# A change to a kernel

A Trainium2 kernel in Tile. Each change is traced through the code before it is run; then its result is given, and at the end why.

## The inputs

From the reference program:

~~~python
D_MODEL = 1024
BATCH = 1
SEQ = 256
DEPTH = 2
CONV_WIDTH = D_MODEL // 2
CONV_HEADS = 8
CONV_K = 3
POOL_WIDTH = D_MODEL // 2
POOL_WINDOWS = (2, 4, 8, 16)
POOL_GROUPS = len(POOL_WINDOWS)
POOL_GROUP_DIM = POOL_WIDTH // POOL_GROUPS
MIX_WIDTH = CONV_WIDTH + POOL_WIDTH
IN_COLS = 4 * CONV_WIDTH + 2 * POOL_WIDTH
NORM_EPS = 1e-6
N_MIXERS = 4
HEAD_DIM = 64
Q_BLOCK = 128
D_FF = 2816
EPS = 1e-6
NEG = -1e30
FORCE = 1e9
NSA_HQ = 16
NSA_HKV = 4
CMP_BLOCK = 32
CMP_STRIDE = 16
CMP_HIDDEN = 256
SEL_BLOCK = 64
SEL_TOPK = 16
NSA_WINDOW = 512
NSA_IN = NSA_HQ * HEAD_DIM + 6 * NSA_HKV * HEAD_DIM + 3 * NSA_HQ
DIFF_H = 8
DIFF_IN = 3 * DIFF_H * 2 * HEAD_DIM
GDN_H = 8
GDN_DK = 128
GDN_DV = 128
GDN_CONV = 4
GDN_CHUNK = 64
GDN_QKV = GDN_H * (2 * GDN_DK + GDN_DV)
GDN_IN = GDN_QKV + 2 * GDN_H + GDN_H * GDN_DV
SWA_HQ = 16
SWA_HKV = 4
SWA_WINDOW = 128
SWA_IN = (SWA_HQ + 2 * SWA_HKV) * HEAD_DIM
f32 = jnp.float32
_drawn_inputs = setup_inputs
def setup_inputs(seed=0):
    out = dict(first_inputs(seed))
    for name, value in second_inputs(seed + 1).items():
        if name != "x":
            out[name + "_2"] = value
    return out
def setup_inputs(seed=0):
    import zlib
    import numpy as np
    out = dict(_drawn_inputs(seed))
    spreads = {}
    factors = {'g_post': 2.785,
     'ffn1_norm_2': 5.364,
     'mix_norm_2': 3.338,
     'ffn2_norm_2': 6.351,
     'nsa_q_norm_2': 8.0,
     'nsa_k_norm_2': 8.0,
     'nsa_cmp_pos_2': 8.0,
     'diff_q_norm_2': 5.885,
     'diff_k_norm_2': 7.162,
     'diff_subln_2': 7.621}
    for name, (base, spread) in spreads.items():
        noise = np.random.default_rng([zlib.crc32(name.encode()), seed]).standard_normal(out[name].shape)
        drawn = base * np.exp(spread * noise) if base else spread * noise
        out[name] = __import__('jax').numpy.asarray(drawn.astype(out[name].dtype))
    for name, factor in factors.items():
        out[name] = (out[name] * factor).astype(out[name].dtype)
    return out
~~~

## The kernel

This version passes the check below. Parts that the changes do not touch are left out, as marked.

~~~python
import math
from contextlib import ExitStack
import numpy as np
import concourse.bass as bass
import concourse.tile as tile
from concourse import mybir
from concourse._compat import with_exitstack
F32 = mybir.dt.float32
F32R = mybir.dt.float32r
I32 = mybir.dt.int32
AF = mybir.ActivationFunctionType
ALU = mybir.AluOpType
AX = mybir.AxisListType
T = 256
# ... lines 15 to 17 left out
NFF = DFF // 128
EPS = 1e-6
NEG = -1e30
CLAMP = -1e29
WIN = (2, 4, 8, 16)
NCMP = 15
CB = 32
NSLOPE = [2.0 ** (-8.0 * i / 16) for i in range(1, 17)]
DSLOPE = [2.0 ** (-8.0 * i / 8) for i in range(1, 9)]
LAM_INIT = 0.8 - 0.6 * math.exp(-0.3)
RING_RAW, RING_HI, RING_LO = 4, 3, 3
# ... lines 29 to 34 stand in the diff
          ("win", 10): [(1, 0, 1)], ("wout", 0): [(1, 1, 0)], ("wout", 1): [(1, 2, 0)], ("wout", 2): [(1, 3, 0)],
          ("gap", 0): [(1, 4, 1), (1, 5, 1), (1, 6, 1), (1, 7, 1)]}
ADA_PE = [(l, j) for v in ADA_AT.values() for l, j, pe in v if pe]
URG = 300
RS_A, RS_B, RS_C = 0.3755206278511626, -3.334403276049452, 4.9973733441164345
class Layout:
    def __init__(self):
        self.cols = {}
        self.n = 0
    def add(self, name, n):
        self.cols[name] = (self.n, n)
        self.n += n
CL = Layout()
for _n, _w in (("ident", 128), ("ones", 128), ("nbias", 384),
               ("cbias", 30), ("valid", 2), ("invalid", 2), ("corr", 64), ("nsl", 32), ("nsl4", 32), ("invs", 16), ("invd", 32)):
    CL.add(_n, _w)
PL = Layout()
for _n, _w in (("g_pre", 16), ("b_ada", 48), ("g_post", 16), ("ccol", 8), ("w_conv", 24), ("pool_scale", 8),
               ("ffn1", 16), ("mix", 16), ("ffn2", 16), ("kn0", 1), ("kn12", 2), ("qn", 1), ("dqn", 1), ("dkn", 1), ("subln", 1), ("pos", 32),
# ... lines 54 to 56 left out
def weave(prep, post):
    hi, lo = prep
    n, m = len(lo), len(post)
    out = list(hi)
    i = j = 0
    while i < n or j < m:
        if j < m and (i >= n or j * n <= i * m):
            out.append(post[j])
            j += 1
        else:
            out.append(lo[i])
            i += 1
    return out
class Stream:
    def __init__(self, nc, pool):
        self.nc, self.pool = nc, pool
        self.src, self.raw, self.hl, self.done = [], [], [], []
# ... lines 74 to 76 left out
    def add(self, ap, cols, split=True):
        self.src.append((ap, cols, split))
        self.raw.append(None)
        self.hl.append(None)
        self.done.append(False)
        return len(self.src) - 1
    def pump(self):
        while self.nd < len(self.src) and (self.nd < RING_RAW or self.done[self.nd - RING_RAW]):
            i = self.nd
            ap, cols, _ = self.src[i]
            t = self.pool.tile([128, CW], F32, tag="raw", name=f"raw{i}", bufs=RING_RAW)
# ... lines 88 to 90 left out
            for dst, a in self.sides.get(i, ()):
# ... lines 92 to 95 left out
    def ahead(self, i, n):
        while n and i + 1 < len(self.src):
            i += 1
            n -= self.src[i][2]
        return i
    def prep(self, upto):
        nc = self.nc
        hi, lo = [], []
        while self.npd <= min(upto, len(self.src) - 1):
# ... lines 105 to 109 left out
            def alloc(i=i):
                h = self.pool.tile([128, CW], F32R, tag="hi", name=f"hi{i}", bufs=RING_HI)
                l = self.pool.tile([128, CW], F32R, tag="lo", name=f"lo{i}", bufs=RING_LO)
                self.hl[i] = (h, l)
            npiece = 2 if cols >= 512 else 1
            w = cols // npiece
            for p in range(npiece):
                def fh(i=i, p=p, w=w, alloc=alloc):
                    if p == 0:
                        alloc()
                    sl = slice(p * w, (p + 1) * w)
# ... lines 121 to 131 left out
def body(ctx: ExitStack, tc, d, out, stop=99):
    nc = tc.nc
    V, A, PE = nc.vector, nc.scalar, nc.tensor
    sb = ctx.enter_context(tc.tile_pool(name="sb", bufs=1))
    ps = ctx.enter_context(tc.tile_pool(name="ps", bufs=1, space=bass.MemoryType.PSUM))
    st = Stream(nc, sb)
    def mm(o, lhsT, rhs, start, stop):
        PE.matmul(o, lhsT, rhs, start=start, stop=stop, skip_group_check=True)
    def mm3(o, wh, wl, ah, al, start, stop):
        mm(o, wh, ah, start, False)
        mm(o, wh, al, False, False)
        mm(o, wl, ah, False, stop)
    def t512(name, dt=F32):
        return sb.tile([128, 512], dt, tag="t512", name=name, bufs=8)
    def t256(name):
        return sb.tile([128, 256], F32, tag="t256", name=name, bufs=4)
    def tiny(name, n):
        return sb.tile([128, 64], F32, tag="tiny", name=name, bufs=12)[:, :n]
    def pmm(name):
        return ps.tile([128, 512], F32, tag="mm", name=name, bufs=4)
    def p_s(name):
        return ps.tile([128, 512], F32, tag="s", name=name, bufs=2)
    def p_pt(name):
        return ps.tile([128, 512], F32, tag="pt", name=name, bufs=1)
    def p_o(name):
        return ps.tile([128, 512], F32, tag="o", name=name, bufs=1)
    cst = sb.tile([128, CL.n], F32, name="cst")
    par = sb.tile([128, PL.n], F32, name="par")
    x = sb.tile([128, KD, T], F32, name="x")
    xh = sb.tile([128, KD, T], F32R, name="xh")
    xl = sb.tile([128, KD, T], F32R, name="xl")
    S2 = sb.tile([128, 512], F32, name="S2")
    rB = sb.tile([128, T], F32, name="rB")
    def C(name):
        o, n = CL.cols[name]
        return cst[:, o:o + n]
    def P(name):
        o, n = PL.cols[name]
        return par[:, o:o + n]
    regA = sb.tile([128, NFF * T], F32, tag="regA", name="regA0")
# ... lines 172 to 175 left out
    regB = sb.tile([128, NFF * T], F32R, tag="regB", name="regB0")
    yh, yl = regB[:, 0:2048], regB[:, 2048:4096]
    crow = [t512("crow") for i in range(2)]
# ... lines 179 to 184 left out
    sid = {}
    def add(key, ap, cols, split=True):
        sid[key] = st.add(ap, cols, split)
# ... lines 188 to 190 left out
    for nm, lo, hi in (("win", NKM, 12), ("wout", 0, 4), ("gap", 0, 1)):
        for j in range(lo, hi):
            if nm != "gap":
                add((nm, 0, j), d[nm][0, j], 2048)
# ... lines 195 to 197 left out
            for l, i, pe in ADA_AT.get((nm, j), ()):
# ... lines 199 to 205 left out
    def add_ffn(n):
        for j in range(NFF):
            add(("fin", n, j), d["fin"][n, j], 2048)
        for j in range(4):
            for q, (k0, k1) in enumerate(FK):
# ... lines 211 to 213 left out
    for nm in ("kc", "vc"):
        add((nm,), d["n_" + nm], 2048)
    for nm in ("nk", "w1", "nq0", "w1b", "nv", "gt", "nq1"):
        if nm[:2] == "w1":
            o = 2 * (nm == "w1b")
            for i in range(o, o + 2):
                add(("w1", i), d["n_w1"][i], 2048, False)
        elif nm == "gt":
            add(("gt",), d["n_gt"], 8 * 128)
        else:
            for i in range(2):
                add((nm, i), d[nm][i], 2048)
    for i in range(4):
# ... lines 227 to 237 stand in the diff
    st.sides[sid["wk", 1]] = [(cst[:, NC0:], d["cst"][:, NC0:])]
    st.sides[sid["wk", 3]] = [(par[:, NP0:], d["par"][:, NP0:])]
    st.sides[sid["wk", 5]] = [(wpool, d["wpool"])]
    st.pump()
    state = {"pend": [], "done": False}
    LA = 2
    def run(quanta, pre=(), bg=()):
        for f in pre:
            f()
        n, m, e = len(quanta), len(bg), 0
        for i, q in enumerate(quanta):
# ... lines 249 to 260 left out
    def in_order(on):
        if on:
            state["man"] = tc.manual_schedule(engines=MAN)
            state["man"].__enter__()
        elif state.get("man"):
            state.pop("man").__exit__(None, None, None)
    def step(key, quanta, post, pre=(), extra_bg=(), keep=False):
        i = sid[key] if key is not None else None
        preps = st.prep(st.ahead(i, LA)) if i is not None else ([], [])
        pend = list(state["pend"])
        extra_bg = [urgent(f) for f in extra_bg]
        run(quanta, pre, weave(preps, pend + list(extra_bg)))
        state["pend"] = list(post)
    def pair_quanta(pt, key, ah, al, ks, koff=0, first=True, last=True, order="j", per=4):
        seq = []
        if order == "j":
            seq = [(j, k) for j in range(2) for k in ks]
        else:
            seq = [(j, k) for k in ks for j in range(2)]
        out = []
        for a in range(0, len(seq), per):
            def f(a=a):
                h, l = st.hl[sid[key]]
                for n in range(a, min(a + per, len(seq))):
                    j, k = seq[n]
                    w = slice(k * 256 + j * 128, k * 256 + (j + 1) * 128)
                    if order == "j":
                        s_ = first and k == ks[0]
                    else:
                        s_ = first and n == 0
                    mm3(pt[:, j * 256:(j + 1) * 256], h[:, w], l[:, w], ah(k + koff), al(k + koff),
                        s_, last and k == ks[-1])
            out.append(f)
# ... lines 294 to 296 left out
    def rsqrt(y, v, scratch):
        a, b = scratch
        V.tensor_scalar(y.bitcast(I32), v.bitcast(I32), -0.5, float(0x5F3759DF), op0=ALU.mult, op1=ALU.add)
        V.tensor_tensor(a, y, y, op=ALU.mult)
        V.tensor_tensor(b, a, v, op=ALU.mult)
        V.scalar_tensor_tensor(a, b, RS_B, b, op0=ALU.add, op1=ALU.mult)
        V.scalar_tensor_tensor(y, a, RS_C, y, op0=ALU.add, op1=ALU.mult)
        V.tensor_tensor(a, y, y, op=ALU.mult)
        V.scalar_tensor_tensor(b, a, -0.5 * RS_A ** 3, v, op0=ALU.mult, op1=ALU.mult)
        V.scalar_tensor_tensor(y, b, 1.5 * RS_A, y, op0=ALU.add, op1=ALU.mult)
    tok = {}
    def stats(halves, given=None):
        cell = {"p": given}
        def a():
            p = p_s("ssq")
            n = 0
            for t_ in range(2):
                for hf in range(halves):
                    mm(p[:, t_:t_ + 1], S2[:, hf * 256 + t_ * 128:hf * 256 + (t_ + 1) * 128], C("ones")[:, 0:1],
# ... lines 316 to 318 left out
        def b():
            v = tiny("vx", 2)
            V.tensor_scalar(v, cell["p"][:, 0:2], 1.0 / D, EPS, op0=ALU.mult, op1=ALU.add)
            y = tiny("rx", 2)
# ... lines 323 to 325 left out
                V.tensor_scalar(dg[:, t_ * 128:(t_ + 1) * 128], C("ident"), y[:, t_:t_ + 1], None, op0=ALU.mult)
# ... lines 327 to 342 left out
    def squares(j):
        def c():
# ... lines 345 to 347 left out
            else:
                sq = t512("sq")
# ... lines 350 to 357 left out
    G1 = sb.tile([128, 2, 8], F32, name="G1")
# ... lines 359 to 377 left out
        def f():
            r = st.raw[sid["ada", l, j]]
            for i in range(2):
                V.tensor_tensor_reduce(out=scr, in0=r[:, i * 1024:(i + 1) * 1024], in1=cact, scale=1.0, scalar=0.0,
                                       op0=ALU.mult, op1=ALU.add, accum_out=mod[:, l, 2 * j + i:2 * j + i + 1])
            st.finish(sid["ada", l, j])
            ada_fin(l, j, mod[:, l, 2 * j:2 * j + 2])
        return f
    def make_h(l, k):
        def f():
            t_ = t256("hx")
            V.scalar_tensor_tensor(t_, x[:, k, :], G1[:, l, k:k + 1], rB, op0=ALU.mult, op1=ALU.mult)
            A.activation(xh[:, k, :], t_, AF.Identity, bias=SH[:, l, k:k + 1])
            V.scalar_tensor_tensor(xl[:, k, :], t_, SH[:, l, k:k + 1], xh[:, k, :].bitcast(F32),
                                   op0=ALU.add, op1=ALU.subtract)
        return f
    pp = [sb.tile([128, 384], F32, name=f"pp{i}", tag="P", bufs=5)[:, 0:16 + T] for i in range(2)]
# ... lines 395 to 402 left out
    def post_pool(pt, l, g):
        cell = {}
        def a():
# ... lines 406 to 413 left out
            s_ = 1
# ... lines 415 to 436 left out
    def post_uc(pt, l, j):
# ... lines 438 to 441 left out
        def b():
            w = P("w_conv")[:, (l * 4 + j) * 3:(l * 4 + j) * 3 + 3]
            c1, c2, c3 = t256("c1"), t256("c2"), sb.tile([128, 384], F32, tag="PT", name="cv", bufs=3)[:, 0:256]
# ... lines 445 to 461 left out
    def post_y(pv, half):
        def a():
            if half == 0:
                ycell["ss"] = tiny("ssy", 4)
            for t_ in range(2):
                q = 2 * half + t_
                sq = t512("sq")
# ... lines 469 to 477 left out
    def norm_y():
        ss, v = ycell["ss"], ycell["v"]
# ... lines 480 to 483 left out
        for t_ in range(2):
            V.tensor_scalar(dg[:, t_ * 128:(t_ + 1) * 128], C("ident"), y[:, t_:t_ + 1], None, op0=ALU.mult)
# ... lines 486 to 498 left out
    def sq_pe(j):
        def a():
            sq = t512("sq")
# ... lines 502 to 509 left out
    def y_quanta(pv, l, m):
        half, part = m % 2, 1 - m // 2
        seq = [(t_, i) for t_ in range(2) for i in range(4)]
        if m < 3:
            seq = [(t_, i) for i in range(4) for t_ in range(2)]
        out_ = []
        for a0 in range(0, 8, 2):
            def f(a0=a0):
                h, lo = st.hl[sid["wout", l, m]]
                for t_, i in seq[a0:a0 + 2]:
                    k = part * 4 + i
                    tsl = slice(k * 256 + t_ * 128, k * 256 + (t_ + 1) * 128)
                    w = slice(i * 512, (i + 1) * 512)
                    mm(pv[t_], yh[:, tsl], h[:, w], k == 4, False)
                    mm(pv[t_], yl[:, tsl], h[:, w], False, False)
                    mm(pv[t_], yh[:, tsl], lo[:, w], False, k == 3)
# ... lines 526 to 529 left out
        def f():
            r = st.raw[sid["ada", l, j]]
            p = cell["p"] = bank("ad")
            for k in range(8):
                g = k % 3
                mm(p[g * 32:(g + 1) * 32, 0:256], cst_c[:, k, :], r[:, k * 256:(k + 1) * 256], k < 3, k > 4)
            t_ = cell["t"] = t256("adr")
            A.copy(t_[0:96], p[0:96, 0:256])
            st.finish(sid["ada", l, j])
# ... lines 539 to 562 left out
            def f(i=i):
                h, l = st.hl[sid["wk", k]]
                for j in range(2):
                    w = slice(i * 256 + j * 128, i * 256 + (j + 1) * 128)
                    mm3(kpt[i][:, j * 256:(j + 1) * 256], h[:, w], l[:, w], X_H(k), X_L(k), k == 0 and j == 0, k == 7)
# ... lines 568 to 573 left out
    for l in range(2):
# ... lines 575 to 590 left out
        for j in range(NKM if l == 0 else 0, 12):
            key = ("win", l, j)
# ... lines 593 to 631 left out
    def boundary():
        pend = state["pend"]
        cut = len(pend) - 3
        state["pend"] = []
        return pend[:cut], pend[cut:]
# ... lines 637 to 700 left out
        for t_ in range(2):
# ... lines 702 to 709 left out
    def tok_quanta(pv, key, half, ahead=False):
        seq = [(t_, i) for t_ in range(2) for i in range(4)]
# ... lines 712 to 715 left out
            def f(a0=a0):
                h, l = st.hl[sid[key]]
                for t_, i in seq[a0:a0 + 2]:
                    k = half * 4 + i
                    tsl = slice(t_ * 128, (t_ + 1) * 128)
                    w = slice(i * 512, (i + 1) * 512)
                    mm(pv[t_], xh[:, k, tsl], h[:, w], k == 0, False)
                    mm(pv[t_], xl[:, k, tsl], h[:, w], False, False)
                    mm(pv[t_], xh[:, k, tsl], l[:, w], False, k == 7)
# ... lines 725 to 746 left out
            def f():
                p = p_pt(nm + "T")
                for j in range(2):
                    for t_ in range(2):
                        PE.transpose(p[:, j * 256 + t_ * 128:j * 256 + (t_ + 1) * 128],
                                     cell["qn"][t_][:, (2 * n + j) * 128:(2 * n + j + 1) * 128], C("ident"))
                dst[n](p)
            return f
        return [a, b, c, e(0), e(1)]
    def tr_unit(u, eng=None):
        def f():
            p = p_pt("PT")
            for i in range(3):
                PE.transpose(p[:, i * 128:(i + 1) * 128], u["s"][:, i * 128:(i + 1) * 128], C("ident"))
            s_ = sb.tile([128, 384], F32, tag="PT", name="PTs", bufs=3)
            A.copy(s_, p[:, 0:384])
            u["pt"] = s_
        return f
    def pipeline(units, lag_x=1, lag_t=2, lag_v=3):
        n = len(units)
        slots = []
        for s_ in range(n + lag_v):
# ... lines 769 to 779 left out
    def post_res(pt, j, gnext):
        def a():
            xx = x[:, 2 * j:2 * j + 2, :].rearrange("p k t -> p (k t)")
            V.tensor_tensor(xx, pt, xx, op=ALU.add)
        return [a] + post_x(j, gnext)
    def out_proj(key, oh, ol, gnext, plan, rest):
        O_H = lambda k: oh[:, k * 256:(k + 1) * 256]
        O_L = lambda k: ol[:, k * 256:(k + 1) * 256]
        pts = [pmm(f"op{i}") for i in range(3)]
        pq = lambda i, ks, first, last, per=4: pair_quanta(pts[i], (key, i), O_H, O_L, ks, first=first, last=last,
                                                           order="k", per=per)
        pend = list(state["pend"])
        state["pend"] = []
        for n, (ks, bg) in enumerate(plan):
            qs = [q for i in range(3) for q in pq(i, ks, n == 0, False, 2)]
# ... lines 795 to 802 left out
        pt = pmm("op3")
        step((key, 3), pair_quanta(pt, (key, 3), O_H, O_L, range(8), order="j"), post_res(pt, 3, gnext))
        state["pend"] = state["pend"] + stats(2)
    def nsa():
        ra = sb.tile([128, NFF * T], F32, tag="regA", name="nsaA")
        rb = sb.tile([128, NFF * T], F32R, tag="regB", name="nsaB")
        oh, ol = rb[:, 0:2048], rb[:, 2048:4096]
# ... lines 810 to 812 left out
        vv = ra[:, 4104:5128]
# ... lines 814 to 822 left out
        def init():
# ... lines 824 to 830 left out
        def post_c(pt, pi):
            def a():
                rv = rB[:, None, :]
                lo = c2[pi][0:64].rearrange("p (a b) t -> p a b t", b=2)
                hi = c2[pi][64:128].rearrange("p (a b) t -> p a b t", b=2)
# ... lines 836 to 888 left out
        def ktilde_a():
# ... lines 890 to 892 left out
            kk = sb.tile([128, 128], F32, tag="ge", name="kk", bufs=3)
            V.tensor_copy(kk[:, 0:60], p[:, 0:60])
            sq = sb.tile([128, 128], F32, tag="ge", name="ksq", bufs=3)
# ... lines 896 to 903 left out
        def ktilde_b():
# ... lines 905 to 909 left out
            for n_ in range(2):
                pa = slice(n_ * 64, n_ * 64 + 64)
                hd = lambda t_: t_[pa].rearrange("p (i n c) -> p n i c", i=2, n=2)[:, n_]
                V.scalar_tensor_tensor(ksel[pa, :, 0:15], hd(cell["kk"]), gk0[pa], hd(y), op0=ALU.mult, op1=ALU.mult)
        pre, late = boundary()
        pt = pmm("kc")
        step(("kc",), pair_quanta(pt, ("kc",), X_H, X_L, range(8), order="k"), late + [init] + post_c(pt, 0), pre=pre)
        pt = pmm("vc")
        step(("vc",), pair_quanta(pt, ("vc",), X_H, X_L, range(8)), post_c(pt, 1) + [fill_kcp(0), fill_kcp(1)])
        def k_dst(b):
            def f(p):
                o = ksel[:, :, 16:272] if b == 0 else kwin
                A.activation(o, two(p), AF.Copy, scale=gq[:, b:b + 1])
# ... lines 923 to 925 left out
        def group(key, post, ahead=False, bg0=(), bg1=()):
            pv = [pmm(key + "0"), pmm(key + "1")]
            step((key, 0), tok_quanta(pv, (key, 0), 0, ahead), [], extra_bg=bg0)
            step((key, 1), tok_quanta(pv, (key, 1), 1), post(pv), extra_bg=bg1)
        def post_v(pv):
            def f():
                for t_ in range(2):
                    A.activation(vv[:, t_ * 512:(t_ + 1) * 512], pv[t_], AF.Copy, scale=tok["r"][:, t_:t_ + 1])
            return [f]
# ... lines 935 to 958 left out
        obank = {}
        def gate_view(g, b):
            return gts.rearrange("p (t kv g b) -> p t kv g b", t=2, kv=4, g=4)[:, :, :, g, b]
        def cmp_units(g):
            u = {}
            def b(us):
                s_ = sb.tile([128, 128], F32, tag="ge", name="sc", bufs=3)[:, 0:120].rearrange(
# ... lines 966 to 969 left out
            def b1():
                s8 = u["s8"]
                mx = tiny("cmx", 8)
# ... lines 973 to 978 left out
            def b2():
# ... lines 980 to 984 left out
                rc = tiny("crc", 8)
# ... lines 986 to 991 left out
            def c():
# ... lines 993 to 995 left out
                s_ = sb.tile([128, 384], F32, tag="PT", name="PCs", bufs=3)
# ... lines 997 to 1002 left out
        def pair_unit(g, i, b, cmp_b):
            us = [{}, {}]
            slopes = [NSLOPE[(2 * i + n) * 4 + g] for n in range(2)]
            W = (slice(0, 128), slice(128, 384))
            c0 = 16 if b == 0 else 0
            WS = ((0, 128 + c0), (128 + c0, 384 + 2 * c0))
            kk = ksel if b == 0 else kwin
            qo = i * 256
            def S():
                for u in us:
                    u["p"] = p_s("S")
                for t_, (s0, s1) in enumerate(WS):
                    for n, u in enumerate(us):
                        pa = slice(n * 64, n * 64 + 64)
                        mm(u["p"][:, s0:s1], qhat[g][pa, qo + t_ * 128:qo + (t_ + 1) * 128],
                           kk[pa, i, 0:s1 - s0], True, True)
            def M():
                mx = tiny("mx", 4)
                nb = C("nbias")
# ... lines 1022 to 1028 left out
                for n, u in enumerate(us):
                    u["s"] = sb.tile([128, 384], F32, tag="P", name="P", bufs=5)
                    for t_, w in enumerate(W):
                        ws = slice(WS[t_][0] + c0, WS[t_][1])
                        V.tensor_tensor_reduce(out=u["s"][:, w], in0=u["p"][:, ws], in1=nb[:, w], scale=1.0,
                                               scalar=-3e38, op0=ALU.add, op1=ALU.max,
                                               accum_out=mx[:, 2 * n + t_:2 * n + t_ + 1])
                nm_ = tiny("nm", 4)
# ... lines 1037 to 1039 left out
            def X():
                l = tiny("l", 4)
                for n, u in enumerate(us):
                    for t_, w in enumerate(W):
                        q = 2 * n + t_
                        A.activation(u["s"][:, w], u["s"][:, w], AF.Exp, bias=us[0]["nm"][:, q:q + 1],
                                     scale=slopes[n], accum_out=l[:, q:q + 1])
                us[0]["l"] = l
            def G():
                rc = tiny("rc", 4)
                V.reciprocal(rc, us[0]["l"])
                rv = rc.rearrange("p (n t) -> p n t", n=2)
                gv = gts.rearrange("p (t kv g b) -> p kv t g b", t=2, kv=4, g=4)[:, 2 * i:2 * i + 2, :, g, 1 + b]
                V.tensor_tensor(rv, rv, gv, op=ALU.mult)
                for n, u in enumerate(us):
                    for t_, w in enumerate(W):
                        V.tensor_scalar(u["s"][:, w], u["s"][:, w], rc[:, 2 * n + t_:2 * n + t_ + 1], None, op0=ALU.mult)
            def Tr():
                for u in us:
                    tr_unit(u)()
            def Av():
                if i == 0 and b == 0:
                    obank[g] = p_o("O")
                o = obank[g]
                vo = b * 256 + i * 128
                for kb in range(2):
                    for n, u in enumerate(us):
                        mm(o[n * 64:(n + 1) * 64, i * 256 + kb * 128:(i + 1) * 256],
                           vv[:, kb * 512 + vo + n * 64:kb * 512 + vo + (n + 1) * 64],
                           u["pt"][:, 0:256] if kb == 0 else u["pt"][:, 256:384],
                           i == 0 and b == 0 and kb == 0, kb == 1)
            return {"S": S, "M": M, "X": X, "G": G, "T": Tr, "V": Av}
        def evac(g):
            def f():
                w = slice(g * 512, (g + 1) * 512)
                A.copy(oh[:, w], obank[g])
                V.tensor_tensor(ol[:, w], obank[g], oh[:, w].bitcast(F32), op=ALU.subtract)
# ... lines 1077 to 1079 left out
        slots = pipeline(units, 1, 1, 2)
        seq = {g: [] for g in range(4)}
        mark = {}
        for s_, sl in enumerate(slots):
            g, r = s_ // 4, s_ % 4
            lst = seq[min(g, 3)]
            lst += sl
            if g < 4 and r == 1:
                lst.append(cmps[g][1])
            elif g < 4 and r == 2:
                lst += [cmps[g][2], cmps[g][3]]
            if r == 1 and g >= 1:
                lst += [cmps[g - 1][4], evac(g - 1)]
                mark.setdefault(g, len(lst))
        group("nq1", lambda pv: norm_tok(pv, C("invs")[:, 8:16], [q_dst(2), q_dst(3)], "nq1"),
              bg0=seq[0][:len(seq[0]) // 2], bg1=seq[0][len(seq[0]) // 2:])
        pend_, state["pend"] = state["pend"], []
        run([], (), weave(([], pend_), seq[1]))
        cut = mark[3]
        out_proj("no", oh, ol, P("ffn2")[:, 0:8],
                 [([0, 1], seq[2]), ([2, 3], seq[3][:cut]), ([4, 5], seq[3][cut:])], [6, 7])
# ... lines 1101 to 1103 left out
    ffn(1, P("ffn1")[:, 8:16])
    if stop == 4:
        return dump()
    ffn(2, P("mix")[:, 8:16])
    if stop == 5:
        return dump()
    def diff():
        ra = sb.tile([128, NFF * T], F32, tag="regA", name="difA")
        rb = sb.tile([128, NFF * T], F32R, tag="regB", name="difB")
        oh, ol = rb[:, 0:2048], rb[:, 2048:4096]
        vv = ra[:, 0:2048]
        hat = [ra[:, 2048 + (g % 3) * 1024:2048 + (g % 3 + 1) * 1024] for g in range(4)]
        gk = sb.tile([128, 1], F32, name="gk")
        nlam = sb.tile([128, 1], F32, name="nlam")
        gsub = sb.tile([128, 1], F32, name="gsub")
        def init():
            V.tensor_scalar(gk, P("dkn"), P("dqn"), 0.125, op0=ALU.mult, op1=ALU.mult)
            lm = P("lam").rearrange("p (a b c) -> p a b c", a=2, b=2)
            pr = t256("lamp")[:, 0:128].rearrange("p (a c) -> p a c", a=2)
            V.tensor_tensor(pr, lm[:, :, 0], lm[:, :, 1], op=ALU.mult)
            ls = tiny("ls", 2)
            V.tensor_reduce(ls, pr, axis=AX.X, op=ALU.add)
            A.activation(ls, ls, AF.Exp)
# ... lines 1127 to 1251 stand in the diff
    return np.asarray(v, np.float32).reshape(-1, 128).T
def _pack(w, cols):
    k = w.shape[0] // 128
    w = w[:, np.asarray(cols).reshape(-1)].reshape(k, 128, -1, 256)
    return np.ascontiguousarray(w.transpose(2, 1, 0, 3)).reshape(-1, 128, k * 256)
def _pack_rows(w, width):
    k = w.shape[0] // 128
    per = 2048 // width
    w = w.reshape(k // per, per, 128, width).transpose(0, 2, 1, 3)
    return np.ascontiguousarray(w).reshape(k // per, 128, per * width)
def _consts():
    c = {}
    c["ident"] = np.eye(128)
# ... lines 1265 to 1271 left out
    iv[:, 0:4] = np.repeat(1.0 / np.array(DSLOPE), 2).reshape(4, 4)
    c["invd"] = np.tile(iv.reshape(-1), (128, 1))
    nb = np.zeros((128, 384))
    for t0, c0, n in ((0, 0, 128), (128, 128, 256)):
        dist = (p[:, None] + t0) - np.arange(n)[None, :]
        nb[:, c0:c0 + n] = np.where(dist >= 0, -dist, NEG)
    c["nbias"] = nb
# ... lines 1279 to 1286 left out
def _layout(inp):
    f = lambda n: np.asarray(inp[n], np.float32)
    r = {}
    r["x"] = np.ascontiguousarray(f("x")[0].T.reshape(8, 128, T).transpose(1, 0, 2))
# ... lines 1291 to 1293 left out
    p["ccol"] = f("c").reshape(8, 128).T
# ... lines 1295 to 1297 left out
    p["w_conv"] = np.concatenate([w.T.reshape(4, 128, 3).transpose(1, 0, 2).reshape(128, 12) for w in f("w_conv")], 1)
    p["pool_scale"] = np.concatenate([_tiles(v) for v in f("pool_scale")], 1)
    for k, n in (("ffn1", "ffn1_norm_2"), ("mix", "mix_norm_2"), ("ffn2", "ffn2_norm_2")):
# ... lines 1301 to 1322 left out
    for j in range(4):
        cols.append(np.concatenate([blk(j * 128), blk(1024 + j * 128)]))
        cols.append(np.concatenate([blk(512 + j * 128), blk(1536 + j * 128)]))
    r["win"] = np.stack([_pack(w, cols) for w in f("w_in")])
    seq4 = [np.arange(j * 256, (j + 1) * 256) for j in range(4)]
    wk = f("w_in")[0][:, np.concatenate(cols[:NKM])]
    r["wk"] = np.ascontiguousarray(wk.reshape(8, 128, NKM * 256).transpose(1, 0, 2))
    r["wout"] = np.stack([np.stack([_pack_rows(w[r0:r0 + 512, h0:h0 + 512], 512)[0] for r0 in (512, 0) for h0 in (0, 512)])
# ... lines 1331 to 1334 left out
    r["fin"] = np.stack([_pack(fi[n % 2][n // 2], fcols) for n in range(4)])
    r["fout"] = np.stack([_pack(fo[n % 2][n // 2], seq4) for n in range(4)])
    w = f("nsa_w_in_2")[0]
    for nm, o in (("kc", 1024), ("vc", 1280)):
        r["n_" + nm] = _pack(w, [np.arange(o, o + 256)])[0]
    r["nv"] = _pack_rows(np.concatenate([w[:, 1792:2048], w[:, 2304:2560]], 1), 512)
    r["nk"] = _pack_rows(np.concatenate([w[:, 1536:1792], w[:, 2048:2304]], 1), 512)
    gt = np.zeros((8, 128, 128), np.float32)
    gt[:, :, 0:48] = w[:, 2560:2608].reshape(8, 128, 48)
    r["n_gt"] = np.ascontiguousarray(gt.transpose(1, 0, 2)).reshape(128, 1024)
    hcols = [np.concatenate([np.arange((kv * 4 + g) * 64, (kv * 4 + g + 1) * 64) for kv in range(4)]) for g in range(4)]
    for i in range(2):
        r[f"nq{i}"] = _pack_rows(w[:, np.concatenate(hcols[2 * i:2 * i + 2])], 512)
    w1 = f("nsa_cmp_w1_2")[0]
    w1 = [_pack_rows(w1[i], 256) for i in range(2)]
    r["n_w1"] = np.stack([w1[i % 2][i // 2] for i in range(4)])
    r["n_out"] = _pack(f("nsa_w_out_2")[0][np.concatenate(hcols)], seq4)
    w = f("diff_w_in_2")[0]
    r["d_v"] = np.concatenate([_pack_rows(w[:, 2048 + i * 512:2048 + (i + 1) * 512], 512) for i in range(2)])
# ... lines 1354 to 1360 stand in the diff
    import concourse.tile as _tile
    from concourse.bass_utils import run_bass_kernel_spmd as _run
    nc = _bacc.Bacc("TRN2", target_bir_lowering=False, num_devices=1)
    arrays, d = {}, {}
    for name, a in _layout(inputs).items():
        key = f"in_{name}_dram"
        arrays[key] = a
        d[name] = nc.dram_tensor(key, a.shape, mybir.dt.from_np(a.dtype), kind="ExternalInput").ap()
    out = nc.dram_tensor("out_0_dram", (128, KD, T), F32, kind="ExternalOutput").ap()
    with _tile.TileContext(nc) as tc:
        body(tc, d, out)
    r = _run(nc, [arrays], core_ids=[0])
    o = r.results[0]["out_0_dram"]
    return np.ascontiguousarray(o.transpose(1, 0, 2).reshape(D, T).T)[None]
~~~

## The check

Each version is built for the chip and then run in the instruction-level simulator with its race detector on. The run must end, and the outputs must be finite and agree with the reference within bounds. A version can fail by a data race, a semaphore race, a deadlock, NaN or inf, wrong values, a read of memory that it has not written, or a refusal by the build. The simulator fills memory that was never written with NaN and refuses most reads of bytes that still belong to an earlier tile. Tile gives a tile its slot at its first write; tiles of one tag take their slots in the order in which the code first writes them, while other ready work may be reordered; a deadlock over slots is found when the kernel is built.

## Change 1, to the kernel above

~~~diff
--- before.py
+++ after.py
@@ -29,6 +29,10 @@
 CW = 2048
 NKM = 6
 GAP_WIN = 2
+DORD = (("dqk", 0), ("dv", 0), ("dqk", 1), ("dqk", 2), ("dqk", 3), ("dv", 1))
+DSEQ = ("S0", "M0", "S1", "X0", "M1", "G0", "X1", "T0", "V0", "G1", "T1", "V1", "N1", "N2", "N3", "O")
+DOFF = {"norm": (0, 1, 2, 4, 5), "S0": 6, "M0": 6, "S1": 7, "X0": 7, "M1": 7, "G0": 8, "X1": 8, "T0": 9, "G1": 9, "V0": 10,
+        "T1": 10, "V1": 11, "N1": 11, "N2": 12, "N3": 12, "O": 14}
 ET = mybir.EngineType
 MAN = {ET.PE, ET.DVE, ET.Activation}
 ADA_AT = {("win", 6): [(0, 8, 1)], ("win", 7): [(0, 9, 1)], ("win", 8): [(0, 10, 1)], ("win", 9): [(0, 11, 1)],
@@ -227,11 +231,12 @@
         add(("no", i), d["n_out"][i], 2048)
     add_ffn(1)
     add_ffn(2)
-    for i in range(4):
-        add(("dv", i), d["d_v"][i], 2048)
-    for g in range(4):
+    for nm, g in DORD:
         for i in range(2):
-            add(("dqk", g, i), d["d_qk"][g, i], 2048)
+            if nm == "dv":
+                add(("dv", 2 * g + i), d["d_v"][2 * g + i], 2048)
+            else:
+                add(("dqk", g, i), d["d_qk"][g, i], 2048)
     for i in range(4):
         add(("do", i), d["d_out"][i], 2048)
     add_ffn(3)
@@ -1127,125 +1132,194 @@
             V.tensor_tensor(nlam, ls[:, 1:2], ls[:, 0:1], op=ALU.subtract)
             V.tensor_scalar(nlam, nlam, -LAM_INIT, None, op0=ALU.add)
             V.tensor_scalar(gsub, P("subln"), 1.0 - LAM_INIT, None, op0=ALU.mult)
-        pre, late = boundary()
+        W = (slice(0, 128), slice(128, 384))
         def post_v(pv, vh):
             def f():
                 for t_ in range(2):
                     A.activation(vv[:, t_ * 1024 + vh * 512:t_ * 1024 + (vh + 1) * 512], pv[t_], AF.Copy,
                                  scale=tok["r"][:, t_:t_ + 1])
             return f
-        for vh in range(2):
-            pv = [pmm("dv0"), pmm("dv1")]
-            step(("dv", 2 * vh), tok_quanta(pv, ("dv", 2 * vh), 0, vh == 0), late if vh == 0 else [],
-                 pre=pre if vh == 0 else ())
-            step(("dv", 2 * vh + 1), tok_quanta(pv, ("dv", 2 * vh + 1), 1),
-                 ([init] if vh == 0 else []) + [post_v(pv, vh)])
-        obank = {}
         def qk_dst(g):
             return [lambda p: A.copy(hat[g][:, 0:512], p),
                     lambda p: A.activation(hat[g][:, 512:1024], p, AF.Copy, scale=gk)]
-        W = (slice(0, 128), slice(128, 384))
-        def head(h):
-            us = [{}, {}]
-            slope = DSLOPE[h]
-            c3 = {}
-            def S():
-                ht, o = hat[h // 2], (h % 2) * 256
-                for u in us:
-                    u["p"] = p_s("S")
-                for t_, w in enumerate(W):
-                    for n, u in enumerate(us):
-                        pa = slice(n * 64, n * 64 + 64)
-                        mm(u["p"][:, w], ht[pa, o + t_ * 128:o + (t_ + 1) * 128],
-                           ht[pa, 512 + o:512 + o + (t_ + 1) * 128], True, True)
-            def M():
-                mx = tiny("mx", 4)
-                nb = C("nbias")
-                for n, u in enumerate(us):
-                    u["s"] = sb.tile([128, 384], F32, tag="P", name="P", bufs=5)
+        def heads(i):
+            c = {"s": [None, None]}
+            def S(n):
+                def f():
+                    ps_ = [p_s("S"), p_s("S")]
                     for t_, w in enumerate(W):
-                        V.tensor_tensor_reduce(out=u["s"][:, w], in0=u["p"][:, w], in1=nb[:, w], scale=1.0,
-                                               scalar=-3e38, op0=ALU.add, op1=ALU.max,
-                                               accum_out=mx[:, 2 * n + t_:2 * n + t_ + 1])
-                nm_ = tiny("nm", 4)
-                V.tensor_scalar(nm_, mx, -slope, None, op0=ALU.mult)
-                c3["nm"] = nm_
-            def X():
-                l = tiny("l", 4)
-                for n, u in enumerate(us):
+                        for u in range(2):
+                            pa = slice(u * 64, u * 64 + 64)
+                            mm(ps_[u][:, w], hat[i][pa, n * 256 + t_ * 128:n * 256 + (t_ + 1) * 128],
+                               hat[i][pa, 512 + n * 256:512 + n * 256 + (t_ + 1) * 128], True, True)
+                    c["p", n] = ps_
+                return f
+            def M(n):
+                def f():
+                    if n == 0:
+                        c["mx"], c["nm"], c["l"] = tiny("mx", 8), tiny("nm", 8), tiny("l", 8)
+                    c["s"][n] = []
+                    for u in range(2):
+                        t = sb.tile([128, 384], F32, tag="P", name="P", bufs=5)
+                        c["s"][n].append(t)
+                        for t_, w in enumerate(W):
+                            q = n * 4 + u * 2 + t_
+                            V.tensor_tensor_reduce(out=t[:, w], in0=c["p", n][u][:, w], in1=C("nbias")[:, w], scale=1.0,
+                                                   scalar=-3e38, op0=ALU.add, op1=ALU.max, accum_out=c["mx"][:, q:q + 1])
+                    w = slice(n * 4, n * 4 + 4)
+                    V.tensor_scalar(c["nm"][:, w], c["mx"][:, w], -DSLOPE[2 * i + n], None, op0=ALU.mult)
+                return f
+            def X(n):
+                def f():
+                    for u in range(2):
+                        for t_, w in enumerate(W):
+                            q = n * 4 + u * 2 + t_
+                            A.activation(c["s"][n][u][:, w], c["s"][n][u][:, w], AF.Exp, bias=c["nm"][:, q:q + 1],
+                                         scale=DSLOPE[2 * i + n], accum_out=c["l"][:, q:q + 1])
+                return f
+            def G(n):
+                def f():
+                    if n == 0:
+                        c["rc"], c["ra"] = tiny("rc", 8), tiny("rat", 4)
+                    w = slice(n * 4, n * 4 + 4)
+                    V.reciprocal(c["rc"][:, w], c["l"][:, w])
+                    ra = c["ra"][:, n * 2:n * 2 + 2]
+                    V.scalar_tensor_tensor(ra, c["l"][:, n * 4:n * 4 + 2], nlam, c["rc"][:, n * 4 + 2:n * 4 + 4],
+                                           op0=ALU.mult, op1=ALU.mult)
+                    s0, s1 = c["s"][n]
                     for t_, w in enumerate(W):
-                        q = 2 * n + t_
-                        A.activation(u["s"][:, w], u["s"][:, w], AF.Exp, bias=c3["nm"][:, q:q + 1], scale=slope,
-                                     accum_out=l[:, q:q + 1])
-                c3["l"] = l
-            def G():
-                rc = tiny("rc", 4)
-                V.reciprocal(rc, c3["l"])
-                V.tensor_scalar(rc[:, 2:4], rc[:, 2:4], nlam, None, op0=ALU.mult)
-                s0, s1 = us[0]["s"], us[1]["s"]
-                for t_, w in enumerate(W):
-                    V.tensor_scalar(s0[:, w], s0[:, w], rc[:, t_:t_ + 1], None, op0=ALU.mult)
-                    V.scalar_tensor_tensor(s0[:, w], s1[:, w], rc[:, 2 + t_:3 + t_], s0[:, w],
-                                           op0=ALU.mult, op1=ALU.add)
-            def Av():
-                p = p_o("dO")
-                v = lambda kb: vv[:, kb * 1024 + h * 128:kb * 1024 + (h + 1) * 128]
-                pt_ = us[0]["pt"]
-                mm(p[:, 0:128], pt_[:, 0:128], v(0), True, True)
-                mm(p[:, 128:256], pt_[:, 128:256], v(0), False, False)
-                mm(p[:, 128:256], pt_[:, 256:384], v(1), False, True)
-                o = t256("dOs")
-                A.copy(o, p[:, 0:256])
-                c3["o"] = o
-            def N():
-                o = c3["o"]
-                v, y = tiny("sv", 2), tiny("sy", 2)
-                sq = t256("dsq")
-                for t_ in range(2):
-                    w = slice(t_ * 128, (t_ + 1) * 128)
-                    V.tensor_tensor_reduce(out=sq[:, w], in0=o[:, w], in1=o[:, w], scale=1.0, scalar=0.0,
-                                           op0=ALU.mult, op1=ALU.add, accum_out=v[:, t_:t_ + 1])
+                        V.scalar_tensor_tensor(s0[:, w], s1[:, w], ra[:, t_:t_ + 1], s0[:, w], op0=ALU.mult, op1=ALU.add)
+                return f
+            def Tr(n):
+                def f():
+                    p = p_pt("PT")
+                    for j in range(3):
+                        PE.transpose(p[:, j * 128:(j + 1) * 128], c["s"][n][0][:, j * 128:(j + 1) * 128], C("ident"))
+                    c["pt", n] = sb.tile([128, 384], F32, tag="PT", name="PTs", bufs=3)
+                    A.copy(c["pt", n], p[:, 0:384])
+                return f
+            def Av(n):
+                def f():
+                    if n == 0:
+                        c["o"] = p_o("dO")
+                    p, o, pt_ = c["o"], n * 256, c["pt", n]
+                    v = lambda kb: vv[:, kb * 1024 + (2 * i + n) * 128:kb * 1024 + (2 * i + n + 1) * 128]
+                    mm(p[:, o:o + 128], pt_[:, 0:128], v(0), n == 0, True)
+                    mm(p[:, o + 128:o + 256], pt_[:, 128:256], v(0), False, False)
+                    mm(p[:, o + 128:o + 256], pt_[:, 256:384], v(1), False, True)
+                return f
+            def N1():
+                c["ss"] = tiny("sv", 4)
+                sq = t512("dsq")
+                for q in range(4):
+                    w = slice(q * 128, (q + 1) * 128)
+                    A.activation(sq[:, w], c["o"][:, w], AF.Square, accum_out=c["ss"][:, q:q + 1])
+            def N2():
+                r0 = c["rc"].rearrange("p (n u t) -> p n u t", n=2, u=2)[:, :, 0]
+                v, y = tiny("sw", 4), tiny("sy", 4)
+                c["f"] = y
+                v2, y2 = (t.rearrange("p (n t) -> p n t", n=2) for t in (v, y))
+                V.tensor_tensor(v2, c["ss"].rearrange("p (n t) -> p n t", n=2), r0, op=ALU.mult)
+                V.tensor_tensor(v2, v2, r0, op=ALU.mult)
                 V.tensor_scalar(v, v, 1.0 / 128, EPS, op0=ALU.mult, op1=ALU.add)
-                rsqrt(y, v, (tiny("sa", 2), tiny("sb", 2)))
-                for t_ in range(2):
-                    w = slice(t_ * 128, (t_ + 1) * 128)
-                    V.tensor_scalar(o[:, w], o[:, w], y[:, t_:t_ + 1], None, op0=ALU.mult)
+                rsqrt(y, v, (tiny("sa", 4), tiny("sb", 4)))
+                V.tensor_tensor(y2, y2, r0, op=ALU.mult)
+            def N3():
+                o = c["os"] = t512("dOs")
+                for q in range(4):
+                    w = slice(q * 128, (q + 1) * 128)
+                    A.activation(o[:, w], c["o"][:, w], AF.Copy, scale=c["f"][:, q:q + 1])
             def O():
                 p = p_pt("OT")
-                for t_ in range(2):
-                    PE.transpose(p[:, t_ * 128:(t_ + 1) * 128], c3["o"][:, t_ * 128:(t_ + 1) * 128], C("ident"))
-                w = slice(h * 256, (h + 1) * 256)
-                A.activation(oh[:, w], p[:, 0:256], AF.Copy, scale=gsub)
-                V.scalar_tensor_tensor(ol[:, w], p[:, 0:256], gsub, oh[:, w].bitcast(F32),
-                                       op0=ALU.mult, op1=ALU.subtract)
-            return {"S": S, "M": M, "X": X, "G": G, "T": tr_unit(us[0]), "V": Av, "N": N, "O": O}
-        hs = [head(h) for h in range(8)]
-        seq = {}
-        for h in range(10):
-            lst = seq[h] = []
-            if h < 8:
-                lst += [hs[h]["S"]]
-            if 1 <= h < 9:
-                lst += [hs[h - 1]["G"]]
-            if h < 8:
-                lst += [hs[h]["M"]]
-            if 1 <= h < 9:
-                lst += [hs[h - 1]["T"]]
-            if h < 8:
-                lst += [hs[h]["X"]]
-            if 1 <= h < 9:
-                lst += [hs[h - 1]["V"], hs[h - 1]["N"]]
-            if h >= 2:
-                lst += [hs[h - 2]["O"]]
-        for g in range(4):
-            pv = [pmm("dqk0"), pmm("dqk1")]
-            step(("dqk", g, 0), tok_quanta(pv, ("dqk", g, 0), 0), [], extra_bg=seq[2 * g - 2] if g >= 1 else ())
-            step(("dqk", g, 1), tok_quanta(pv, ("dqk", g, 1), 1),
-                 norm_tok(pv, C("invd")[:, g * 8:(g + 1) * 8], qk_dst(g), f"d{g}"),
-                 extra_bg=seq[2 * g - 1] if g >= 1 else ())
-        out_proj("do", oh, ol, P("ffn2")[:, 8:16], [([0, 1, 2, 3], seq[6]), ([4], seq[7]), ([5], seq[8]), ([6], seq[9])], [7])
+                for q in range(4):
+                    w = slice(q * 128, (q + 1) * 128)
+                    PE.transpose(p[:, w], c["os"][:, w], C("ident"))
+                w = slice(i * 512, (i + 1) * 512)
+                A.activation(oh[:, w], p, AF.Copy, scale=gsub)
+                V.scalar_tensor_tensor(ol[:, w], p, gsub, oh[:, w].bitcast(F32), op0=ALU.mult, op1=ALU.subtract)
+            return {"S0": S(0), "S1": S(1), "M0": M(0), "M1": M(1), "X0": X(0), "X1": X(1), "G0": G(0), "G1": G(1),
+                    "T0": Tr(0), "T1": Tr(1), "V0": Av(0), "V1": Av(1), "N1": N1, "N2": N2, "N3": N3, "O": O}
+        slots = {}
+        def at(s_, f):
+            slots.setdefault(s_, []).append(f)
+        pre, late = boundary()
+        hd = [heads(i) for i in range(4)]
+        late = late + [init]
+        for n, f in enumerate(late):
+            at(n // 2, f)
+        n = 0
+        for f in pre:
+            f()
+        for nm, g in DORD:
+            pv = [pmm(nm + "0"), pmm(nm + "1")]
+            for half in range(2):
+                key = (nm, g, half) if nm == "dqk" else (nm, 2 * g + half)
+                hi, lo = st.prep(st.ahead(sid[key], LA))
+                qs = tok_quanta(pv, key, half, nm == "dqk" and g == 0 and half == 0)
+                for j, q in enumerate(qs):
+                    q()
+                    for f in hi[j::4]:
+                        f()
+                    for f in slots.get(n, ()):
+                        f()
+                    for f in (lo[j // 2:j // 2 + 1] if j % 2 else ()):
+                        f()
+                    n += 1
+            if nm == "dv":
+                slots.setdefault(n, []).insert(0, post_v(pv, g))
+            else:
+                norm = norm_tok(pv, C("invd")[:, g * 8:(g + 1) * 8], qk_dst(g), f"d{g}")
+                for f, o in zip(norm, DOFF["norm"]):
+                    at(n + o, f)
+                for k in DSEQ:
+                    at(n + DOFF[k], hd[g][k])
+        O_H = lambda k: oh[:, k * 256:(k + 1) * 256]
+        O_L = lambda k: ol[:, k * 256:(k + 1) * 256]
+        pts = [None] * 4
+        def oq(j, ch):
+            def f():
+                if pts[j] is None:
+                    pts[j] = pmm(f"op{j}")
+                h, l = st.hl[sid["do", ch]]
+                for k in range(2):
+                    for m in range(2):
+                        w = slice(k * 1024 + (2 * j + m) * 128, k * 1024 + (2 * j + m + 1) * 128)
+                        kk = 2 * ch + k
+                        mm3(pts[j][:, m * 256:(m + 1) * 256], h[:, w], l[:, w], O_H(kk), O_L(kk),
+                            kk == 0 and m == 0, kk == 7)
+            return f
+        plan = [(j, ch) for jj in (0, 2) for ch in (0, 1) for j in (jj, jj + 1)]
+        plan += [(j, 2) for j in range(4)] + [(j, 3) for j in range(4)]
+        hi, lo = st.prep(sid["do", 2])
+        for m, (j, ch) in enumerate(plan):
+            oq(j, ch)()
+            if m == 7:
+                h_, l_ = st.prep(sid["do", 3])
+                hi, lo = hi + h_, lo + l_
+            if m == 11:
+                hi, lo = st.prep(sid["fin", 3, 0])
+            if m == 13:
+                h_, l_ = st.prep(sid["fin", 3, 1])
+                hi, lo = hi + h_, lo + l_
+            if hi:
+                hi.pop(0)()
+            for f in slots.get(n, ()):
+                f()
+            if lo:
+                lo.pop(0)()
+            n += 1
+            if ch == 3:
+                ps_ = post_res(pts[j], j, P("ffn2")[:, 8:16])
+                if j < 3:
+                    slots.setdefault(n, []).extend(ps_)
+                else:
+                    state["pend"] = ps_ + stats(2)
+        left = [k for k in slots if k >= n and slots[k]]
+        assert not left, left
+    in_order(True)
     diff()
     if stop == 6:
+        in_order(False)
         return dump()
     ffn(3, None, final=True)
 def _tiles(v):
@@ -1354,7 +1428,7 @@
     dq = [np.concatenate([blk(2 * g * 128), blk((2 * g + 1) * 128), blk(1024 + 2 * g * 128), blk(1024 + (2 * g + 1) * 128)])
           for g in range(4)]
     r["d_qk"] = np.stack([_pack_rows(w[:, c_], 512) for c_ in dq])
-    r["d_out"] = _pack(f("diff_w_out_2")[0], seq4)
+    r["d_out"] = _pack_rows(f("diff_w_out_2")[0], 1024)
     return r
 def kernel(**inputs):
     import concourse.bacc as _bacc
~~~

### Trace

1. Hunks in order.
   - Constants: new `DORD`, `DSEQ`, `DOFF`, which hold a projection order and slot offsets.
   - Stream order: the `dv`/`dqk` chunks are added in `DORD` order. This touches the rings `raw`, `hi` and `lo`.
   - `diff()`: `head(h)` becomes `heads(i)`, two heads per unit. It touches PSUM tags `s`, `pt`, `o` and `mm`, SBUF tags `P`, `PT`, `tiny` and `t512`, the views `vv` and `hat` of `difA`, and `oh`/`ol`. Work is placed by `at(slot, f)`.
   - Output projection: `out_proj` is replaced by `oq`, with four `mm` banks over 16 plan entries.
   - `in_order(True)` precedes `diff()`.
   - `_layout`: `d_out` is packed with `_pack_rows(..., 1024)`.

2. Slot numbers. `tok_quanta` walks 8 `seq` entries two at a time, and `hi[j::4]` agrees, so each half has 4 quanta and each group has 8. The value of `n` after each group is: dqk0 8, dv0 16, dqk1 24, dqk2 32, dqk3 40, dv1 48. The plan then takes n = 48 to 63.
   Unit i is placed relative to the end of its own `dqk` group, so the bases are 8, 24, 32 and 40.

3. Stream order against weight use. The adds follow `DORD` with two chunks each, and the loop consumes in the same order with `key = (nm, g, half)` or `(nm, 2 * g + half)`. With `LA = 2` each step prepares one new chunk of 2048 columns.
   `npiece` is 2. Under this one-chunk rate `hi[j::4]` issues both hi pieces, and the lo pieces go at j = 1 and j = 3.
   At the end, the step for `("dv", 3)` reaches do 0 and do 1. Does the ring of 3 stall? do 2 replaces dv 3, which is finished. do 3 is allocated at m = 7, and do 0 is last read at m = 5. fin 0 comes at m = 11, with do 1 last read at m = 7. fin 1 comes at m = 13, with do 2 last read at m = 11. Each release precedes its reuse in program order.

4. PSUM tags under in-order issue.
   - `s` (2 slots): S0 takes both, M0 reads them in the same slot, and S1 follows one slot later. No circular wait.
   - `pt` (1 slot): each transpose function ends with its own reads.
   - `o` (1 slot): written at base + 10, last read by N3 at base + 12. The nearest next unit writes 8 slots after this unit's first write, that is, at base + 18.
   - `mm` (4 slots): `pts[0]` and `pts[1]` at m = 0 and 1 take the dqk3 banks, whose norm items end by slot 45. `pts[2]` comes at m = 4, after the dv1 evacuation in slot 48.

5. SBUF tags. A unit holds four `P` tiles out of 5, and the last is released by T1 at base + 10. The next M0 is at the earliest base + 14.
   The `tiny` tiles of a unit are mx, nm, l, rc, rat, sv, sw, sy, sa and sb: 10 against 12 even if all lived together. By the time the later ones are made, mx and nm are free. The share that `norm_tok` uses is left out.

6. Accumulation in `Av`. n = 0 starts with True on columns 0:128, which clears the written-bits of the whole bank. The Trainium skill's PSUM page says a later matmul without the flag overwrites where the bit is clear. Columns 128:256 and then 256:512 are therefore first overwritten, and 128:256 and 384:512 are next added to. `oq` flags only kk = 0, m = 0 of each bank. Both are sound.

7. Output packing. With width 1024, chunk `ch` holds two 128-row blocks at `k * 1024`, and `oq` reads `k * 1024 + (2 * j + m) * 128` with `kk = 2 * ch + k`. Unit i writes `oh` columns i*512 to (i+1)*512, which are kk = 2i and 2i + 1.
   The O items fall at 22, 38, 46 and 54. The first reads are at 48 for ch 0, 50 for ch 1, 56 for ch 2 and 60 for ch 3. Each write comes first.

8. `hat` reuse. `hat[3]` shares columns with `hat[0]`. Unit 0 reads it at slots 14 and 15, and the norm of dqk3 writes it at 44 and 45. Ordered.

9. Who writes `vv` before `Av` reads it? The write is `vv[:, t_ * 1024 + vh * 512:...]` in `post_v(pv, g)`, placed at the front of slot n after its `dv` group: slot 16 for vh = 0 and slot 48 for vh = 1.
   The read is `vv[:, kb * 1024 + (2 * i + n) * 128:...]`.
   - Unit 0: columns 0:256 (+1024) at slots 18 and 19, after 16.
   - Unit 1: columns 256:512 at slots 34 and 35, after 16.
   - Unit 2: columns 512:768 and 1536:1792 at slots 32 + 10 = 42 and 43. These belong to vh = 1, which is written at slot 48.
   - Unit 3: columns 768:1024 at 50 and 51, after 48.
   Unit 2 therefore reads before its writer.

10. Could anything else fill those columns under `difA`? `vv = ra[:, 0:2048]` and `hat` starts at column 2048. The only other write to `vv` is vh = 0, which covers 0:512 and 1024:1536. `difA` is a fresh tile of tag `regA`, so any old bytes there belong to an earlier tile.
   Could slot counting close the gap? Unit 2's V0 is 10 quanta after the end of dqk2, and two whole groups of 8, dqk3 and dv1, lie between that end and `post_v(pv, 1)`. A different count in the first group shifts both alike.
   Could Tile reorder the read behind the write? Program order gives a write-after-read dependency, so the write waits for the read. `in_order(True)` fixes the PE order as well.

11. Would the build stop first? The printed lines show no circular wait on slots (steps 3 to 5). `difA` already has its slot from the hat and vh = 0 writes, so the early read finds an allocated tile. No data race arises either, since the later write is ordered behind the read. The closing assert on `slots` passes: the last placed items are O at 54 and the `post_res` items after n = 61, 62 and 63. These spill only if that list reaches slot 64, and j = 2 finishes at m = 14, so its items land in slot 63.

12. Forecast: the weights, banks and output projection hold. The `Av` of unit 2 takes V of heads 4 and 5 from columns of `difA` that nothing has written yet, on every schedule. The simulator should refuse that read, or return NaN from it. The refusal is met first.

Verdict before the run: it reads memory that it has not written, or goes out of bounds (chance of passing: 3 in 100).

### Result

The version read memory that it had not written, or went out of bounds.

~~~text
RuntimeError: Attempt to read data for sbuf tensor difA_10709 (id: 1129) accessed memory that's potentially conflicting with
  - gh2_8593 (line 643, id: 951)
~~~

## Trying a fix

Step 9 found this fault: unit 2's `Av` reads `vv` at slots 42 and 43, before slot 48 writes it. The message's `difA_10709` is `vv`'s tile; `gh2_8593` is likely the earlier owner. Delaying unit 2's tail works; moving `dv1` ahead would push unit 3's `O` past its readers.

~~~diff
--- before.py
+++ after.py
@@ -1273,5 +1273,5 @@
                     at(n + o, f)
                 for k in DSEQ:
-                    at(n + DOFF[k], hd[g][k])
+                    at(n + DOFF[k] + (6 if g == 2 and k[0] in "VNO" else 0), hd[g][k])
         O_H = lambda k: oh[:, k * 256:(k + 1) * 256]
         O_L = lambda k: ol[:, k * 256:(k + 1) * 256]
~~~

Unit 2's V0 moves to 48, behind `post_v` at the front of that slot. N3 lands at 50, listed before unit 3's V0, so the single `o` bank is free. O at 52 precedes ch 2 at 56. Two `PT` tiles live longer, but three slots hold them; `rc` also lives longer among the 12 `tiny` slots. Residual risk is a left-out user of these tags or a hidden second fault. Chance of passing: 85 in 100.

The patched version passed the check.

The pass confirms the order: V0 of unit 2 at slot 48 follows `post_v(pv, 1)`, and `O` at 52 precedes ch 2 at 56; the patched version was not run on a chip. It cures the fault. With the projection order kept, slot 48 is the earliest that V0 could use, and the other moved items keep their distances from it. Given up is the placing of unit 2's V0 to `O`, slots 42 to 46 before the patch, among the quanta of the `dv` 1 projection, slots 40 to 47.

## Why change 1 failed

The deciding rule comes from code and message: a read traced before its write gets the bytes already there, and Tile then makes the write wait for the read. The kernel before the change ran every `dv` step before the first `dqk` step, and that protected these lines. A chip would be harmed (not run): the matmul would take old bytes as V, by the code's order alone.

The trace in hindsight. The forecast was right. Step 9 decided it, and step 10 rightly excluded another writer.

Step 12 named refusal or NaN and put the refusal first; the message confirms the refusal. Step 5 left out the `tiny` share of `norm_tok`, and this does not bear on the fault. Step 2 rested on a left-out loop header; slots 42 and 48 depend on its count of 4 quanta per half, which the printed `seq[a0:a0 + 2]` over 8 entries supports. The patched version runs the same banks, weights and packing, with only V0, V1, N1, N2, N3 and `O` of unit 2 shifted.

To carry over. When a projection is moved later in a hand-placed schedule, compute for each consumer unit the slot of its read and the slot of the write of those exact columns. Early units may be safe while a middle one reads first.
